# A change to a kernel

A Trainium2 kernel in raw Bass. Each change is traced through the code before it is run; then its result is given, and at the end why.

## The inputs

From the reference program:

~~~python
D_MODEL = 1024
BATCH = 1
SEQ = 256
DEPTH = 2
DEC_BATCH = 8
DEC_SEQ = 8
PAST_LEN = 2048
PAGE_SIZE = 128
HEAD_DIM = 64
N_HEADS = 8
N_KV_HEADS = 2
GROUP = N_HEADS // N_KV_HEADS
ATTN_DIM = N_HEADS * HEAD_DIM
KV_DIM = N_KV_HEADS * HEAD_DIM
WINDOW = 128
ATTN_SCALE = HEAD_DIM ** -0.5
CONV_DIM = 256
CONV_WIDTH = 3
N_MEM = 256
MEM_HEADS = 4
MEM_DIM = MEM_HEADS * HEAD_DIM
N_BRANCH = 3
IN_DIM = ATTN_DIM + 2 * KV_DIM + 3 * CONV_DIM + MEM_DIM + N_BRANCH * D_MODEL
D_FF = 2816
N_EXPERTS = 8
TOP_K = 2
N_DENSE = (DEPTH + 1) // 2
N_MOE = DEPTH // 2
ALPHA = (2 * DEPTH) ** 0.25
BETA = (8 * DEPTH) ** -0.25
LN_EPS = 1e-5
kernel_name = "hybrid_swa_sink_shortconv_memxattn_moe_deepnorm_step"
~~~

The reference program's inputs, by name, type and shape:

~~~text
x_prompt: float32 [1, 256, 1024]
x_sample: float32 [8, 8, 1024]
mem_prompt: float32 [1, 256, 1024]
cache_win_k: float32 [2, 8, 128, 2, 64]
cache_win_v: float32 [2, 8, 128, 2, 64]
cache_conv: float32 [2, 8, 2, 256]
cache_mem_k: float32 [2, 8, 256, 4, 64]
cache_mem_v: float32 [2, 8, 256, 4, 64]
w_in: float32 [2, 1024, 4864]
conv_w: float32 [2, 3, 256]
sink: float32 [2, 8]
p_attn: float32 [2, 512, 1024]
p_conv: float32 [2, 256, 1024]
p_mem: float32 [2, 256, 1024]
w_o: float32 [2, 1024, 1024]
w_mem_k: float32 [2, 1024, 256]
w_mem_v: float32 [2, 1024, 256]
ln1_g: float32 [2, 1024]
ln1_b: float32 [2, 1024]
ln2_g: float32 [2, 1024]
ln2_b: float32 [2, 1024]
ffn_w_gate: float32 [1, 1024, 2816]
ffn_w_up: float32 [1, 1024, 2816]
ffn_w_down: float32 [1, 2816, 1024]
router_w: float32 [1, 1024, 8]
router_b: float32 [1, 8]
exp_w_gate: float32 [1, 8, 1024, 2816]
exp_w_up: float32 [1, 8, 1024, 2816]
exp_w_down: float32 [1, 8, 2816, 1024]
~~~

## The kernel

This version passes the check below. Parts that the changes do not touch are left out, as marked.

~~~python
from contextlib import ExitStack
import concourse.bass as bass
from concourse import mybir
F32 = mybir.dt.float32
F32R = mybir.dt.float32r
BF16 = mybir.dt.bfloat16
I32 = mybir.dt.int32
U32 = mybir.dt.uint32
ALU = mybir.AluOpType
ACT = mybir.ActivationFunctionType
AX = mybir.AxisListType.X
P = 128
D = 1024
KD = D // P
# ... lines 15 to 18 left out
T = NP + NS
HD = 64
NEG = -1.0e30
SCALE = HD ** -0.5
ALPHA = 4 ** 0.25
# ... lines 24 to 29 stand in the diff
UNIT = 2048
RING = 6
HI_RING = 3
HALVES = (slice(0, UNIT // 2), slice(UNIT // 2, UNIT))
RING_MOE = 11
AHEAD = HI_RING - 1
# ... lines 36 to 40 left out
          + [3840 + 256 * i for i in range(4)]
          + [1792 + 256 * i for i in range(4)])
def layer_units(l):
    z = [("z", l, i) for i in range(19)]
# ... lines 45 to 51 stand in the diff
UNIT_OF = {u: n for n, u in enumerate(STREAM)}
HIDDEN = [(512 * h, min(512, FF - 512 * h)) for h in range(6)]
def matrix_units(kind, first, halves):
    units = []
    for h in range(first, first + halves):
        at, width = HIDDEN[h]
        units += [(kind, at, width, k, UNIT // width) for k in range(0, KD, UNIT // width)]
# ... lines 59 to 70 left out
MOE_FIRST = RING_MOE - 3
# ... lines 72 to 108 left out
def beside_units():
    after = {0: [], 1: [("event", "memk", 0, 0)], 3: []}
# ... lines 111 to 118 left out
    order = {"pv": 0, "event": 1, "scores": 2}
    for w in after:
        after[w].sort(key=lambda x: 3 if x[0] == "event" and x[1] != "probs" else order[x[0]])
# ... lines 122 to 127 left out
for _u in layer_units(0):
# ... lines 129 to 134 left out
    else:
        OUTS += [("wo", 2 * _u[2]), ("wo", 2 * _u[2] + 1)]
OUT_NO = {o: n for n, o in enumerate(OUTS)}
OUT_SIGNAL, _mid = {}, 0
for _k, _u in enumerate(layer_units(0)):
    _n = {"z": 2, "wo": 2, "pattn": 4, "pconv": KD, "pmem": KD}[_u[0]]
    for _m in range(_n):
        _mid += _m < _n - 1
        OUT_SIGNAL[OUTS[len(OUT_SIGNAL)]] = (_k, _m == _n - 1, _mid)
# ... lines 144 to 149 stand in the diff
        end = nc.sbuf_usable_end
        place = {"at": base}
        def at(name, shape, dt, offset):
            words = 1
            for s in shape[1:]:
                words *= s
            assert offset + 4 * words <= end, (name, offset + 4 * words - end)
            return nc.alloc_sbuf_tensor_at(name, shape, dt, offset=offset)
        def take(name, shape, dt=F32):
# ... lines 159 to 164 left out
        def sem(name):
            return ctx.enter_context(nc.semaphore(name))
        ring_at = place["at"]
        raw = [at(f"raw{s}", [P, UNIT], F32, ring_at + 4 * UNIT * s) for s in range(RING)]
        low = [at(f"low{s}", [P, UNIT], F32R, ring_at + 4 * UNIT * s) for s in range(RING)]
        place["at"] = ring_at + 4 * UNIT * RING
        high = [take(f"high{s}", [P, UNIT], F32R) for s in range(HI_RING)]
# ... lines 172 to 175 left out
        mean_of = take("mean_of", [P, P])
# ... lines 177 to 183 left out
        eps = take("eps", [P, 1])
        std_at = place["at"]
        std = take("std", [P, T])
# ... lines 187 to 198 left out
        mix_at = place["at"]
        gate = take("gate", [P, KD, T])
        sq_dense = at("sq_dense", [P, KD, T], F32, mix_at)
# ... lines 202 to 227 left out
        xstage = at("xstage", [P, 3, D], F32, mix_at)
        mstage = at("mstage", [P, 2, D], F32, mix_at + 12288)
        mTh = at("mTh", [P, KD, NP], F32R, oah_at)
        mTl = at("mTl", [P, KD, NP], F32R, oah_at + 8192)
        mtok = at("mtok", [P, 2, 2, 256], F32, mix_at + 36864)
        vstage = at("vstage", [76, P], F32, mix_at + 40960)
        hTh = at("hTh", [P, 22, T], F32R, mix_at)
# ... lines 235 to 240 stand in the diff
        xsam = take("xsam", [P, D], F32R)
        xel = take("xel", [P, KD, 2 * P], F32R)
        acc = take("acc", [P, 3, D])
# ... lines 244 to 246 left out
        ygh = take("ygh", [P, 2, D], F32R)
# ... lines 248 to 285 left out
        raw_moe = raw + [at(f"raw{s}", [P, UNIT], F32, ext_at + 4 * UNIT * (s - RING))
                         for s in range(RING, RING_MOE)]
        gain = at("gain", [P, D], F32, ring_at + 4 * UNIT)
        shift = at("shift", [P, D], F32, ring_at + 4 * UNIT + 4 * D)
        low_moe = low + [at(f"low{s}", [P, UNIT], F32R, ext_at + 4 * UNIT * (s - RING))
                         for s in range(RING, RING_MOE)]
        ps = ctx.enter_context(nc.psum_tensor("ps", [P, 8, 512], F32))
# ... lines 293 to 298 stand in the diff
        unit_done = sem("unit_done")
        zeroed = sem("zeroed")
        ld_x = [sem(f"ld_x{t}") for t in range(3)]
# ... lines 302 to 333 left out
        ld_memk = sem("ld_memk")
        ld_memv = sem("ld_memv")
        ld_wink = sem("ld_wink")
# ... lines 337 to 343 stand in the diff
        std_done = sem("std_done")
        rstd_done = sem("rstd_done")
        normed = sem("normed")
# ... lines 347 to 351 left out
        ff_h = sem("ff_h")
        ff_hi = sem("ff_hi")
        ff_lo = sem("ff_lo")
        down_mm = sem("down_mm")
# ... lines 356 to 400 left out
        START = [(bank, k % 3, 4 * (k // 3)) for k, bank in enumerate((2, 3, 4, 5, 6, 7))]
# ... lines 402 to 411 left out
        def attention_out(j):
# ... lines 413 to 422 left out
            if kind == "smem":
                for a in range(2):
                    for p in range(2):
                        h = slice(64 * a, 64 * a + 64)
                        src = ps[h, 3, 128 * p:128 * p + 128].rearrange("p (b c) -> p b c", c=32)[
# ... lines 428 to 436 left out
        def unit_source(u):
# ... lines 438 to 444 left out
            if kind == "pconv":
                return A["p_conv"][l].rearrange("(k p) n -> p k n", p=P)
            if kind == "pmem":
                return A["p_mem"][l].rearrange("(k p) n -> p k n", p=P)
            if kind == "wo":
                return A["w_o"][l].rearrange("(k p) n -> p k n", p=P)[:, :, 256 * i:256 * i + 256]
            if kind == "fg":
                return A["ffn_w_gate"][0].rearrange("(k p) n -> p k n", p=P)[:, :, 256 * i:256 * i + 256]
# ... lines 453 to 459 stand in the diff
        def _(sp):
            for t in range(2):
                sp.dma_start(xstage[:, t, :], A["x_prompt"][0, 128 * t:128 * t + 128, :]).then_inc(ld_x[t], 16)
            sp.dma_start(xstage[0:64, 2, :], A["x_sample"].rearrange("b t d -> (b t) d")).then_inc(ld_x[2], 16)
            for h in range(2):
                ks = slice(4 * h, 4 * h + 4)
                sp.dma_start(tiled(raw[0], 256)[:, ks], unit_source(STREAM[0])[:, ks]).then_inc(ld_first[h], 16)
            for n, u in enumerate(STREAM):
                if n == 0:
                    continue
                if n == 1:
                    for t in range(2):
                        sp.dma_start(mstage[:, t, :], A["mem_prompt"][0, 128 * t:128 * t + 128, :]).then_inc(ld_mem, 16)
                s = n % RING
                if n >= RING:
                    sp.wait_ge(unit_done, n - RING + 1)
                if u[0] == "pattn":
                    rows = A["p_attn"][u[1]].rearrange("(a g d) n -> a d g n", a=2, g=4)
                    for a in range(2):
                        sp.dma_start(tiled(raw[s], 512)[64 * a:64 * a + 64],
# ... lines 480 to 486 stand in the diff
                unit = EXPERT[m % NX]
                s = (m + MOE_FIRST) % RING_MOE
                if unit[0] == "d":
                    i = unit[1]
                    src = A["exp_w_down"][0][expert(e), 256 * i:256 * i + 256, :]
                    sp.dma_start(tiled(raw_moe[s], D), src.rearrange("o (k p) n -> p (o k) n", p=P)).then_inc(ld[s], 16)
                    return
                kind, at, width, k, nk = unit
                src = A["exp_w_gate" if kind == "g" else "exp_w_up"][0][expert(e), P * k:P * (k + nk), at:at + width]
                sp.dma_start(tiled(raw_moe[s], width), src.rearrange("o (k p) n -> p (o k) n", p=P)).then_inc(ld[s], 16)
            def pair_of_experts(step):
                experts = [(step * 2 + i) % NE for i in range(3)]
                for m in range(2, NPAIR + 2):
                    sp.wait_ge(unit_done, step * NPAIR + (N_DENSE - RING_MOE + m + 1))
                    expert_unit(experts[m // NX], m)
            sp.wait_ge(pv_mm, 2 * NJ)
            sp.wait_ge(tr_mm, 2 * N_EVENTS)
            for m in range(2):
                expert_unit(0, m)
            sp.wait_ge(unit_done, N_DENSE)
            sp.wait_ge(dma_mid, 16 * (8 + 20 * 2))
            for step in range(PAIRS - 1):
                pair_of_experts(step)
            sp.wait_ge(rt_total, 1)
# ... lines 511 to 513 left out
            sp.wait_ge(unit_done, total * NPAIR + (N_DENSE - RING_MOE + 5))
            for buf, name in ((gain, "ln2_g"), (shift, "ln2_b")):
                sp.dma_start(buf[:, :], A[name][1:2, :].to_broadcast([P, D])).then_inc(ld_gb, 16)
            for t, (t0, tn) in enumerate(TILES):
                sp.wait_ge(fin_cp, t + 1)
                dst = (O["y_prompt"][0, t0:t0 + tn, :] if t < 2
                       else O["y_sample"].rearrange("b t d -> (b t) d"))
                sp.dma_start(dst, yout[0:tn, t, :]).then_inc(dma_y, 16)
            sp.wait_ge(dma_y, 16 * 3)
        @block.gpsimd
        def _(pool):
            steps = [0]
            def link(ins):
                steps[0] += 1
                ins.then_inc(pchain, 1)
                pool.wait_ge(pchain, steps[0])
# ... lines 530 to 532 left out
            pool.memset(mean_of[:, :], 1.0 / D).then_inc(const, 1)
# ... lines 534 to 538 left out
            pool.memset(eps[:, :], EPS).then_inc(const, 1)
# ... lines 540 to 543 left out
            for i, name in enumerate(("ln1_g", "ln1_b", "ln2_g", "ln2_b")):
                pool.dma_start(vstage[16 * i:16 * i + 16, :],
                               A[name].rearrange("l (k p) -> (l k) p", p=P)).then_inc(ld_vec, 16)
            pool.dma_start(vstage[64:76, :], A["conv_w"].rearrange("l w (k p) -> (l w k) p", p=P)).then_inc(ld_vec, 16)
# ... lines 548 to 555 left out
            pool.wait_ge(ld[UNIT_OF[MEM_UNITS[-1]]], 16)
            load_mem_k(0, 0)
            load_mem_v(0, 0)
            for l in range(2):
                pool.dma_start(sink_p[:, l, :], A["sink"][l:l + 1, :].to_broadcast([P, 8])).then_inc(ld_const, 16)
                for kv in range(2):
                    for b in range(4):
                        pool.dma_start(
                            sink_s[32 * b:32 * b + 32, l, kv:kv + 1],
                            A["sink"][l, 4 * kv:4 * kv + 4].unsqueeze(1).to_broadcast([4, 8]).unsqueeze(2)
                        ).then_inc(ld_const, 16)
            for i, (buf, name) in enumerate(((mtok, "mem_k_prompt"), (mv, "mem_v_prompt"))):
                for l in range(2):
                    pool.wait_ge(mem_cp, 2 * i + l + 1)
# ... lines 570 to 579 stand in the diff
                if l == 0:
                    for c in range(2):
                        for name, out in (("cache_win_k", "win_k_sample"), ("cache_win_v", "win_v_sample")):
                            pool.dma_start(O[out][c, :, 0:P - TS].rearrange("b j h d -> b (j h d)"),
                                           A[name][c, :, TS:P].rearrange("b j h d -> b (j h d)")).then_inc(dma_out, 16)
# ... lines 585 to 587 left out
                pool.dma_start(wstage[:, :, :], A["cache_win_k"][l].rearrange("b j h d -> j b (h d)")).then_inc(ld_wink, 16)
# ... lines 589 to 591 left out
                pool.dma_start(win_v[:, :, :], A["cache_win_v"][l].rearrange("b j h d -> j b (h d)")).then_inc(ld_winv, 16)
# ... lines 593 to 600 left out
                pool.dma_start(O["conv_prompt"][l, 0], uout[0:2, :]).then_inc(dma_mid, 16)
                pool.dma_start(O["conv_sample"][l].rearrange("b r c -> (b r) c"), uout[2:18, :]).then_inc(dma_mid, 16)
                if l == 0:
                    pool.wait_ge(tr_mm, e0 + EVENT_NO[("wink", 0, 0)] + 1)
# ... lines 605 to 610 stand in the diff
            pool.dma_start(rb[:, :], A["router_b"][0:1, :].rearrange("o e -> e o")).then_inc(ld_const, 16)
            link(pool.memset(ones[:, :], 1.0))
            link(pool.memset(slot[:, :, :].bitcast(F32), 0.0))
            link(pool.memset(ygh[:, :, :].bitcast(F32), 0.0))
# ... lines 615 to 624 left out
        def _(act):
            def hi(n):
                if n >= N_DENSE:
                    hi_moe(0, n - N_DENSE)
                    return
# ... lines 630 to 636 stand in the diff
                act.wait_ge(unit_done, step * NPAIR + (N_DENSE + m - HI_RING + 1))
                act.activation(high[(N_DENSE + m) % HI_RING][:, :], raw_moe[s][:, :], ACT.Copy).then_inc(hi_done, 1)
            def start_part(k):
                act.wait_ge(start_tr, k + 1)
                bank, t, f = START[k]
                t0, tn = TILES[t]
                src = ps[:, bank, :].rearrange("p (f t) -> p f t", t=P)[:, :, 0:tn]
                act.activation((xh if k < X_STARTS else mTh)[:, f:f + 4, t0:t0 + tn], src, ACT.Copy).then_inc(start_hi, 1)
            for h, done in ((0, first_hi), (1, hi_done)):
# ... lines 646 to 648 left out
                act.activation(high[0][:, HALVES[h]], raw[0][:, HALVES[h]], ACT.Copy).then_inc(done, 1)
            hi(1)
            act.wait_ge(const, CONSTS)
            def memory():
                for k in range(X_STARTS, len(START)):
                    start_part(k)
                for n, u in enumerate(MEM_UNITS):
                    hi(UNIT_OF[u] + AHEAD)
                    if n in (1, 2):
                        l = n - 1
                        act.wait_ge(mkT_tr, l + 1)
                        act.activation(mkT[:, l, :, :], ps[:, 4 + l, :].rearrange("p (a m) -> p a m", m=256),
                                       ACT.Copy).then_inc(mkT_cp, 1)
            def event_copy(l, e):
                kind, g, r = e
                act.wait_ge(tr_mm, l * N_EVENTS + EVENT_NO[e] + 1)
                if kind == "memk":
                    act.activation(mem_kT[:, 2 * r:2 * r + 2, :, :],
                                   ps_tr[:, :, :].rearrange("p b (a m) -> p b a m", m=256), ACT.Copy).then_inc(tr_cp, 1)
                elif kind == "kvtok":
# ... lines 669 to 672 left out
                    act.activation(uext[:, :, NP + 2:].rearrange("p f (b t) -> p f b t", t=TS + 2)[:, :, :, 0:2],
                                   ps_tr[:, 0, 384:416].rearrange("p (f b r) -> p f b r", f=2, r=2),
                                   ACT.Copy).then_inc(tr_cp, 1)
# ... lines 676 to 693 left out
            def exps(l, j):
# ... lines 695 to 703 left out
                for g in range(n):
                    src, scale = (sc, 1.0) if win else (ps_sc, SCALE)
                    last = act.activation(sc[:, g, 0:w], src[:, g, 0:w], ACT.Exp, bias=small[:, 8 + g:9 + g],
                                          scale=scale, accum_out=small[:, 16 + g:17 + g])
# ... lines 708 to 715 left out
            def z_copy(l, f):
                n = l * len(OUTS) + OUT_NO[("z", f)]
                wait_out(act, l, ("z", f))
                src = ps[:, n % 3, 0:T]
# ... lines 720 to 730 left out
                elif f < 2:
# ... lines 732 to 734 left out
                    for a in range(2):
                        h = slice(64 * a, 64 * a + 64)
                        last = act.activation(qm_diag[h, p, :, (2 * p + a) * 8:(2 * p + a) * 8 + 8],
                                              src[h, NP:T].rearrange("p (b t) -> p b t", t=8), ACT.Copy)
                else:
                    g = (f - 14) % 8
                    if f >= 22:
                        act.wait_ge(merge_done, l * len(MERGES)
# ... lines 743 to 758 stand in the diff
                    out, done = (xh, xh_done) if split else (x, x_done)
                    act.activation(out[:, f, :], sq[:, f, :], ACT.Identity, scale=g, bias=b).then_inc(done, 1)
            def mixer(l):
                units = layer_units(l)
                for i, u in enumerate(units):
                    n = UNIT_OF[u]
                    hi(n + AHEAD)
                    if u[0] == "z":
                        z_copy(l, 2 * u[2])
                        z_copy(l, 2 * u[2] + 1)
                        if u[2] == 7:
                            act.wait_ge(conv_done, l + 1)
                            act.activation(och[:, :, :], hbc[:, 4:6, :], ACT.Copy).then_inc(och_done, 1)
# ... lines 772 to 778 left out
                        else:
                            exps(l, work[1])
                    if u[0] == "pattn":
# ... lines 782 to 787 stand in the diff
                for half in range(2):
                    hi(UNIT_OF[("fg" if half == 0 else "fu", 0, i)] + AHEAD)
                    if half == 0 and i >= 1:
                        act.wait_ge(ff_h, i)
                        act.activation(hTh[:, 2 * i - 2:2 * i, :], hfull[:, (i - 1) % 2, :, :], ACT.Copy).then_inc(ff_hi, 1)
                    if half == 1:
                        act.wait_ge(unit_done, UNIT_OF[("fg", 0, i)] + 1)
                        if i >= 2:
                            act.wait_ge(ff_h, i - 1)
# ... lines 797 to 804 stand in the diff
            def xtok_hi(k):
                t, half = k % 3, slice(512 * (k // 3), 512 * (k // 3) + 512)
                act.wait_ge(xt_mm, k + 1)
                if t < 2:
                    act.activation(xtokh[:, t, half], ps[:, XT_BANK[k], :], ACT.Copy).then_inc(xt_hi, 1)
                else:
                    act.activation(xsam[:, half], ps[:, XT_BANK[k], :], ACT.Copy).then_inc(xt_hi, 1)
            def gathered(first, c, bank=7):
                act.wait_ge(gath_mm, first + (c + 1))
                act.activation(xeh[:, 2 * c:2 * c + 2, :], ps[:, bank, :].rearrange("p (f s) -> p f s", s=2 * P),
                               ACT.Copy).then_inc(xe_hi, 1)
            def hidden_hi(at, h):
                tiles = HIDDEN[h][1] // P
                act.wait_ge(e_tr, at + (h + 1))
                act.activation(heh[:, HID_TILE[h]:HID_TILE[h] + tiles, :],
                               ps[:, 6, 0:P * tiles].rearrange("p (f s) -> p f s", s=P), ACT.Copy).then_inc(e_hi, 1)
            act.wait_ge(rt_mm, 1)
            act.wait_ge(ld_const, CONST_LOADS + 32)
            act.activation(logitT[:, :], ps[0:NE, 0, 0:T], ACT.Identity, bias=rb[:, 0:1]).then_inc(rt_bias, 1)
# ... lines 824 to 827 left out
            def residual(k):
                half = slice(512 * (k // 3), 512 * (k // 3) + 512)
                act.wait_ge(xt_lo, k + 1)
                act.activation(acc[:, k % 3, half], ps[:, XT_BANK[k], :], ACT.Copy, scale=ALPHA).then_inc(acc_cp, 1)
# ... lines 832 to 838 left out
            act.activation(row_f[:, 2:3], eps[:, 0:1], ACT.Copy).then_inc(e_silu, 1)
            def pair_of_experts(step):
                act.activation(row_f[:, 3:4], eps[:, 0:1], ACT.Silu)
                for m in range(NPAIR):
# ... lines 843 to 852 left out
                    if n == NX - 1:
                        act.wait_ge(unit_done, step * NPAIR + (N_DENSE + m + 1))
                        act.wait_ge(slot_cp, step * 3 + 3)
                        act.activation(ygh[:, j, :], ps[:, 0:2, :].rearrange("p b n -> p (b n)"), ACT.Copy,
                                       scale=gs[:, j:j + 1]).then_inc(y_hi, 1)
# ... lines 858 to 864 left out
            def total_of(t):
                act.wait_ge(acc_done, 2 * t + 2)
                act.activation(yout[:, t, :], acc[:, t, :], ACT.Copy, accum_out=stat[:, t, 0:1]).then_inc(sum_done, 1)
            def deviation(t):
# ... lines 869 to 872 left out
                act.activation(stat[:, t, 3:4], stat[:, t, 2:3], ACT.Sqrt, scale=1.0 / D, bias=eps[:, 0:1]).then_inc(sdev_done, 1)
# ... lines 874 to 880 left out
        def _(dve):
            links = [0]
            def link(ins):
                links[0] += 1
                ins.then_inc(chain, 1)
                dve.wait_ge(chain, links[0])
            def lo_moe(step, m):
                s = (m + MOE_FIRST) % RING_MOE
                dve.wait_ge(hi_done, step * NPAIR + (N_DENSE + m + 1))
                dve.tensor_tensor(low_moe[s][:, :], raw_moe[s][:, :],
                                  high[(N_DENSE + m) % HI_RING][:, :].bitcast(F32), ALU.subtract).then_inc(lo_done, 1)
            def lo(n):
                if n >= N_DENSE:
# ... lines 894 to 901 stand in the diff
                src = ps[:, bank, :].rearrange("p (f t) -> p f t", t=P)[:, :, 0:tn]
                high_part, low_part = (xh, xl) if k < X_STARTS else (mTh, mTl)
                dve.wait_ge(start_hi, k + 1)
                dve.tensor_tensor(low_part[:, f:f + 4, t0:t0 + tn], src,
                                  high_part[:, f:f + 4, t0:t0 + tn].bitcast(F32), ALU.subtract).then_inc(start_lo, 1)
            for h, (before_it, done) in enumerate(((first_hi, first_lo), (hi_done, lo_done))):
# ... lines 908 to 910 left out
                dve.tensor_tensor(low[0][:, HALVES[h]], raw[0][:, HALVES[h]],
                                  high[0][:, HALVES[h]].bitcast(F32), ALU.subtract).then_inc(done, 1)
            lo(1)
            def memory():
                for k in range(X_STARTS, len(START)):
                    start_part(k)
                for n, u in enumerate(MEM_UNITS):
                    lo(UNIT_OF[u] + AHEAD)
                    dve.wait_ge(unit_done, UNIT_OF[u] + 1)
# ... lines 920 to 930 left out
            for bg in range(2):
                first, last_key = row_f[:, 2:3], row_f[:, 3:4]
# ... lines 933 to 989 left out
            def conv(l):
# ... lines 991 to 1006 left out
                dve.tensor_tensor(c_gate[:, :, :], c_gate[:, :, :], b_gate, ALU.mult).then_inc(conv_done, 1)
# ... lines 1008 to 1012 left out
            def merge(l, kind, f):
                n = l * len(OUTS) + OUT_NO[(kind, f)]
                wait_out(dve, l, (kind, f))
                if kind == "pconv":
                    dve.scalar_tensor_tensor(merged[:, f, :], gate[:, f, :], 1.0, ps[:, n % 3, 0:T],
                                             ALU.add, ALU.mult).then_inc(merge_done, 1)
                else:
                    link(dve.scalar_tensor_tensor(gate[:, f, :], gate[:, f, :], 1.0, ps[:, n % 3, 0:T], ALU.add, ALU.mult))
                    dve.tensor_tensor(merged[:, f, :], merged[:, f, :], gate[:, f, :], ALU.add).then_inc(merge_done, 1)
            def merged_lo(l, f):
# ... lines 1023 to 1043 stand in the diff
                        dve.wait_ge(xh_done, KD * L + f)
                        dve.tensor_tensor(xl[:, f - 1, :], x[:, f - 1, :], xh[:, f - 1, :].bitcast(F32),
                                          ALU.subtract).then_inc(xl_done, 1)
                    if vec is not None and f < KD:
                        dve.wait_ge(normed, KD * L + f + 1)
                        dve.tensor_scalar(x[:, f, :], sq[:, f, :], vecs[:, vec + f:vec + f + 1],
                                          vecs[:, vec + 16 + f:vec + 17 + f], ALU.mult, ALU.add).then_inc(x_new, 1)
            def mixer(l):
                pending = None
                for i, u in enumerate(layer_units(l)):
# ... lines 1054 to 1072 left out
                    if u == ("z", l, 8):
                        dve.wait_ge(och_done, l + 1)
                        dve.tensor_tensor(ocl[:, :, :], hbc[:, 4:6, :], och[:, :, :].bitcast(F32), ALU.subtract).then_inc(ocl_done, 1)
# ... lines 1076 to 1081 left out
                    for work in SLOTS.get(i, ()):
                        if work[0] == "pv":
                            o_low(l, work[1])
                        elif work[0] == "scores":
# ... lines 1086 to 1091 stand in the diff
            layer_norm(0, 0)
            def ffn_low(i):
                dve.wait_ge(ff_hi, i + 1)
                dve.tensor_tensor(hTl[:, 2 * i:2 * i + 2, :], hfull[:, i % 2, :, :],
                                  hTh[:, 2 * i:2 * i + 2, :].bitcast(F32), ALU.subtract).then_inc(ff_lo, 1)
            for i in range(NBLK):
                lo(UNIT_OF[("fg", 0, i)] + AHEAD)
                if i >= 1:
                    ffn_low(i - 1)
                lo(UNIT_OF[("fu", 0, i)] + AHEAD)
                dve.wait_ge(ff_silu, i + 1)
                dve.wait_ge(unit_done, UNIT_OF[("fu", 0, i)] + 1)
                if i >= 2:
                    dve.wait_ge(ff_lo, i - 1)
# ... lines 1106 to 1119 stand in the diff
            dve.wait_ge(x_done, KD)
            dve.memset(pos[:, :, :], 1.0e6)
            dve.memset(gates[:, :, :], 0.0)
            def xtok_lo(k):
                t, half = k % 3, slice(512 * (k // 3), 512 * (k // 3) + 512)
                dve.wait_ge(xt_hi, k + 1)
                if t < 2:
                    dve.tensor_tensor(xtokl[:, t, half], ps[:, XT_BANK[k], :], xtokh[:, t, half].bitcast(F32),
                                      ALU.subtract).then_inc(xt_lo, 1)
                else:
                    dve.tensor_tensor(xsam[64:128, half], ps[64:128, XT_BANK[k], :], xsam[64:128, half].bitcast(F32),
                                      ALU.subtract).then_inc(xt_lo, 1)
# ... lines 1132 to 1136 left out
            dve.tensor_tensor(pair[:, :, 0:1], top[:, :, 1:2], top[:, :, 0:1], ALU.subtract).then_inc(rt_diff, 1)
# ... lines 1138 to 1251 left out
            def centre(t):
                dve.wait_ge(mean_done, t + 1)
                dve.scalar_tensor_tensor(yout[:, t, :], acc[:, t, :], stat[:, t, 1:2], gain[:, :], ALU.add, ALU.mult
                                         ).then_inc(fin_g, 1)
# ... lines 1256 to 1276 left out
        def _(pe):
            def product(out, wh, wl, ah, al, first, last):
                pe.matmul(out, wh, ah, start=first, stop=False)
                pe.matmul(out, wl, ah, start=False, stop=False)
                return pe.matmul(out, wh, al, start=False, stop=last)
# ... lines 1282 to 1284 left out
            def start_part(k):
                bank, t, f0 = START[k]
# ... lines 1287 to 1296 left out
            def memory():
# ... lines 1298 to 1301 left out
                for n, u in enumerate(MEM_UNITS):
                    wh, wl = weights(UNIT_OF[u])
# ... lines 1304 to 1441 left out
            def free_bank(l, q):
# ... lines 1443 to 1445 left out
                if kind == "z":
                    pe.wait_ge(z_cp, l * 38 + f + 1)
                elif kind == "wo":
# ... lines 1449 to 1454 stand in the diff
                    if n == 0:
                        pe.wait_ge(first_lo, 1)
                        wh, wl = high[0], low[0]
                    else:
                        wh, wl = weights(n)
                    if u[0] in ("z", "wo"):
# ... lines 1461 to 1474 left out
                    if side_by_side:
                        qs = [OUT_NO[tile] for tile in tiles]
                        for k in range(KD):
                            if n == 0 and k % 4 == 0:
                                pe.wait_ge(start_lo, 3 * (k // 4) + 3)
                            if n == 0 and k == KD // 2:
                                pe.wait_ge(lo_done, 1)
# ... lines 1482 to 1493 left out
                    for m, tile in enumerate(() if side_by_side else tiles):
                        q = OUT_NO[tile]
                        free_bank(l, q)
                        for k in range(kn):
                            c = slice(width * k + 128 * m, width * k + 128 * m + 128)
                            last = product(ps[:, (l * len(OUTS) + q) % 3, 0:T], wh[:, c], wl[:, c],
# ... lines 1500 to 1505 stand in the diff
                    for work in SLOTS.get(i, ()):
                        if work[0] == "pv":
                            values(l, work[1])
                        elif work[0] == "event":
# ... lines 1510 to 1533 stand in the diff
                    wh, wl = weights(n)
                    if i >= 2 and half == 0:
                        pe.wait_ge(ff_h, i - 1)
                    order = [(m, k) for m in range(2) for k in range(KD)]
                    if i == 0 and half == 0:
                        order.sort(key=lambda mk: mk[1])
                    for m, k in order:
                        if i == 0 and half == 0 and m == 0:
                            pe.wait_ge(xl_done, k + 1)
                        c = slice(256 * k + 128 * m, 256 * k + 128 * m + 128)
# ... lines 1544 to 1566 stand in the diff
                last = pe.matmul(ps[0:NE, 0, 0:T], rw[:, k, :], x[:, k, :], start=k == 0, stop=k == KD - 1)
            last.then_inc(rt_mm, 1)
            def turn(bank, cols, columns, tn, eye):
                last = pe.transpose(ps[0:tn, bank, cols], columns, eye)
                if tn < P:
                    last = pe.matmul(ps[tn:P, bank, cols], columns, eye, start=True, stop=True)
# ... lines 1573 to 1596 left out
            def gather(c, bank=7):
                for f in range(2):
                    cols = slice(P * (2 * c + f), P * (2 * c + f) + P)
# ... lines 1600 to 1628 left out
            def pair_of_experts(step):
                for m in range(NPAIR):
# ... lines 1631 to 1634 left out
                    wh, wl = high[(N_DENSE + m) % HI_RING], low_moe[(m + MOE_FIRST) % RING_MOE]
# ... lines 1636 to 1649 left out
                    else:
                        kind, col, width, k0, nk = unit
# ... lines 1652 to 1731 left out
def kernel(**inputs):
# ... lines 1733 to 1737 left out
    arrays, A, O = {}, {}, {}
    for name in _INS:
        a = _np.ascontiguousarray(inputs[name])
        arrays[f"in_{name}_dram"] = a
        A[name] = nc.dram_tensor(f"in_{name}_dram", a.shape, _mybir.dt.from_np(a.dtype), kind="ExternalInput").ap()
    for name, shape in _OUTS:
        O[name] = nc.dram_tensor(f"out_{name}_dram", shape, _mybir.dt.float32, kind="ExternalOutput").ap()
# ... lines 1745 to 1747 left out
~~~

## The check

Each version is built for the chip and then run in the instruction-level simulator with its race detector on. The run must end, and the outputs must be finite and agree with the reference within bounds. A version can fail by a data race, a semaphore race, a deadlock, NaN or inf, wrong values, a read of memory that it has not written, or a refusal by the build. The simulator fills memory that was never written with NaN and refuses most reads of bytes that still belong to an earlier tile.

## Change 1, to the kernel above

~~~diff
--- before.py
+++ after.py
@@ -24,6 +24,9 @@
 EPS = 1e-5
 FF = 2816
 NBLK = FF // 256
+KF = FF // P
+DOWN_K = ((0, 8), (8, 16), (16, KF))
+NDOWN = 4 * len(DOWN_K)
 NE = 8
 ROUNDS = 3
 PAIRS = NE // 2
@@ -45,7 +48,7 @@
     return (z[0:11] + [("pconv", l, 0)] + z[11:15] + [("pmem", l, 0)] + z[15:19]
             + [("pattn", l, i) for i in range(2)] + [("wo", l, i) for i in range(4)])
 def ffn_units():
-    return [(k, 0, i) for i in range(NBLK) for k in ("fg", "fu")] + [("fd", 0, i) for i in range(NBLK)]
+    return [(k, 0, i) for i in range(NBLK) for k in ("fg", "fu")] + [("fd", 0, i) for i in range(NDOWN)]
 MEM_UNITS = [(k, l, 0) for k in ("mk", "mv") for l in range(2)]
 STREAM = layer_units(0)[:1] + MEM_UNITS + layer_units(0)[1:] + ffn_units() + layer_units(1)
 N_DENSE = len(STREAM)
@@ -144,6 +147,9 @@
 OUT_MIDS = _mid
 MERGES = [o for o in OUTS if o[0] in ("pconv", "pmem", "pattn")]
 MERGE_NO = {o: n for n, o in enumerate(MERGES)}
+def columns(n):
+    kind, _, i = STREAM[n]
+    return slice(0, 256 * (DOWN_K[i % 3][1] - DOWN_K[i % 3][0]) if kind == "fd" else UNIT)
 def build_trunk(nc, A, O):
     with ExitStack() as ctx:
         base = (nc.sbuf_base + 63) // 64 * 64
@@ -235,6 +241,10 @@
         hTl = at("hTl", [P, 22, T], F32R, mix_at + 4 * 22 * T)
         silu = at("silu", [P, 2, 2, T], F32, mix_at + 8 * 22 * T)
         hfull = at("hfull", [P, 2, 2, T], F32, mix_at + 8 * 22 * T + 16 * T)
+        stats_at = (mix_at + 4 * KD * T, mix_at + 8 * 22 * T)
+        stats = [at(f"stats{i}", [P, 7, T], F32, stats_at[i]) for i in range(2)]
+        S1, S2, SQ, SHIFT, MU = 0, 1, 2, 4, 5
+        MUSQ = 6
         place["at"] = scratch_at
         xtokh = take("xtokh", [P, 2, D], F32R)
         xtokl = take("xtokl", [P, 2, D], F32R)
@@ -293,6 +303,7 @@
         ps_sc = ps[:, 4:6, :].rearrange("p b (s w) -> p (b s) w", w=256)
         ps_tr = ps[:, 6:8, :]
         MEAN, VAR = 4, 5
+        DOWN_BANK = (4, 5, 6, 7, 0, 1, 2, 3)
         ld = [sem(f"loaded{s}") for s in range(RING_MOE)]
         hi_done = sem("hi_done")
         lo_done = sem("lo_done")
@@ -337,7 +348,16 @@
         ld_winv = sem("ld_winv")
         ld_conv = sem("ld_conv")
         resid = sem("resid")
+        first_mm = sem("first_mm")
+        first_cp = sem("first_cp")
+        shifted = sem("shifted")
+        ahead = sem("ahead")
+        summed = sem("summed")
+        sq_summed = sem("sq_summed")
         mean_mm = sem("mean_mm")
+        mean_cp = sem("mean_cp")
+        musq_done = sem("musq_done")
+        var_done = sem("var_done")
         centered = sem("centered")
         squared = sem("squared")
         var_mm = sem("var_mm")
@@ -453,7 +473,8 @@
             if kind == "fu":
                 return A["ffn_w_up"][0].rearrange("(k p) n -> p k n", p=P)[:, :, 256 * i:256 * i + 256]
             assert kind == "fd"
-            return A["ffn_w_down"][0][256 * i:256 * i + 256, :].rearrange("(k p) n -> p k n", p=P)
+            k0, k1 = DOWN_K[i % 3]
+            return A["ffn_w_down"][0][P * k0:P * k1, 256 * (i // 3):256 * (i // 3) + 256].rearrange("(k p) n -> p k n", p=P)
         def tiled(buf, width):
             return buf[:, :].rearrange("p (k n) -> p k n", n=width)
         @block.sync
@@ -480,7 +501,7 @@
                                      rows[a, :, :, 512 * u[2]:512 * u[2] + 512]).then_inc(ld[s], 16)
                 else:
                     src = unit_source(u)
-                    sp.dma_start(tiled(raw[s], src.shape[2]), src).then_inc(ld[s], 16)
+                    sp.dma_start(tiled(raw[s], src.shape[2])[:, 0:src.shape[1]], src).then_inc(ld[s], 16)
             def expert(e):
                 return slice(e, e + 1) if isinstance(e, int) else bass.ds(e, 1)
             def expert_unit(e, m):
@@ -570,10 +591,30 @@
                     for t in range(2):
                         pool.dma_start(O[name][l, 0, 128 * t:128 * t + 128].rearrange("m h d -> m (h d)"),
                                        buf[:, l, t, :]).then_inc(dma_mid, 16)
+            def sums(L):
+                st = stats[L % 2]
+                for f in range(1, KD - 1):
+                    if f == 1:
+                        pool.wait_ge(shifted, 2 * L + 2)
+                    else:
+                        pool.wait_ge(resid, KD * L + f + 1)
+                        pool.wait_ge(summed, 6 * L + f - 1)
+                        pool.wait_ge(sq_summed, 6 * L + f - 1)
+                    pool.tensor_tensor(st[:, S1, :], x[:, 0, :] if f == 1 else st[:, S1, :], x[:, f, :], ALU.add
+                                       ).then_inc(summed, 1)
+                    pool.wait_ge(squared, KD * L + f + 1)
+                    pool.tensor_tensor(st[:, S2, :], st[:, SQ if f == 1 else S2, :], st[:, SQ + f % 2, :], ALU.add
+                                       ).then_inc(sq_summed, 1)
+            def centre(L):
+                pool.wait_ge(mean_cp, L + 1)
+                for f in range(KD):
+                    pool.tensor_tensor(x[:, f, :], x[:, f, :], stats[L % 2][:, MU, :], ALU.subtract).then_inc(centered, 1)
             for l in range(2):
                 e0, j0 = l * N_EVENTS, l * NJ
                 if l == 1:
-                    pool.wait_ge(unit_done, UNIT_OF[("fd", 0, NBLK - 1)] + 1)
+                    sums(1)
+                    centre(1)
+                    pool.wait_ge(unit_done, UNIT_OF[("fd", 0, NDOWN - 1)] + 1)
                     pool.memset(qm_diag[:, :, :, :], 0.0).then_inc(zeroed, 1)
                     pool.memset(uext[:, :, :], 0.0).then_inc(zeroed, 1)
                 pool.dma_start(ustage[:, :], A["cache_conv"][l].rearrange("b r c -> (b r) c")).then_inc(ld_conv, 16)
@@ -605,6 +646,8 @@
                     load_mem_k(1, 0)
                     pool.wait_ge(pv_mm, j0 + 4)
                     load_mem_v(1, 0)
+                sums(2 * l)
+                centre(2 * l)
                 pool.wait_ge(dma_mid, 16 * (8 + 20 * (l + 1)))
             pool.wait_ge(unit_done, N_DENSE)
             pool.dma_start(rw[:, :, :], A["router_w"][0].rearrange("(k p) e -> p k e", p=P)).then_inc(ld_const, 16)
@@ -630,7 +673,7 @@
                 act.wait_ge(ld[n % RING], LD_VALUE[n])
                 if n >= HI_RING:
                     act.wait_ge(unit_done, n - HI_RING + 1)
-                act.activation(high[n % HI_RING][:, :], raw[n % RING][:, :], ACT.Copy).then_inc(hi_done, 1)
+                act.activation(high[n % HI_RING][:, columns(n)], raw[n % RING][:, columns(n)], ACT.Copy).then_inc(hi_done, 1)
             def hi_moe(step, m):
                 s = (m + MOE_FIRST) % RING_MOE
                 act.wait_ge(ld[s], step * LDX_STEP + (LD_BASE[s] + 16 * (m // RING_MOE + 1)))
@@ -743,16 +786,27 @@
                                     + MERGE_NO[("pconv" if f < 30 else "pmem", g)] + 1)
                     last = act.activation(gate[:, g, :], src, ACT.Tanh, scale=0.5)
                 last.then_inc(z_cp, 1)
+            def first_mean(L):
+                act.wait_ge(first_mm, L + 1)
+                act.activation(stats[L % 2][:, SHIFT, :], ps[:, MEAN, 0:T], ACT.Copy, scale=4.0).then_inc(first_cp, 1)
+            def square(L, f):
+                if f < 2:
+                    act.wait_ge(shifted, 2 * L + f + 1)
+                else:
+                    act.wait_ge(resid, KD * L + f + 1)
+                    act.wait_ge(sq_summed, 6 * L + max(f - 2, 1))
+                act.activation(stats[L % 2][:, SQ + f % 2, :], x[:, f, :], ACT.Square).then_inc(squared, 1)
             def layer_norm(L, split, vec):
                 sq = sq_dense
                 if L in (0, 2):
                     act.wait_ge(dma_mid, 16 * (8 + 20 * (L // 2 + 1)))
                 act.activation(row_f[:, 2:3], eps[:, 0:1], ACT.Sqrt)
-                for f in range(KD):
-                    act.wait_ge(centered, KD * L + f + 1)
-                    act.activation(sq[:, f, :], x[:, f, :], ACT.Square).then_inc(squared, 1)
-                act.wait_ge(var_mm, KD * L + KD)
-                act.activation(std[:, :], ps[:, VAR, 0:T], ACT.Sqrt, bias=eps[:, 0:1]).then_inc(std_done, 1)
+                square(L, KD - 2)
+                square(L, KD - 1)
+                act.wait_ge(mean_mm, L + 1)
+                act.activation(stats[L % 2][:, MUSQ, :], ps[:, MEAN, 0:T], ACT.Square).then_inc(musq_done, 1)
+                act.wait_ge(var_done, L + 1)
+                act.activation(std[:, :], std[:, :], ACT.Sqrt, bias=eps[:, 0:1]).then_inc(std_done, 1)
                 for f in range(KD):
                     act.wait_ge(normed, KD * L + f + 1)
                     g, b = vecs[:, vec + f:vec + f + 1], vecs[:, vec + 16 + f:vec + 17 + f]
@@ -782,6 +836,11 @@
                         for f in range(4 * u[2], 4 * u[2] + 4):
                             act.wait_ge(merge_done, l * len(MERGES) + MERGE_NO[("pattn", f)] + 1)
                             act.activation(xh[:, f, :], merged[:, f, :], ACT.Copy, scale=0.5).then_inc(mh_done, 1)
+                    if u[0] == "wo" and u[2] >= 1:
+                        if u[2] == 1:
+                            first_mean(2 * l)
+                        square(2 * l, 2 * u[2] - 2)
+                        square(2 * l, 2 * u[2] - 1)
             mixer(0)
             layer_norm(0, True, 0)
             for i in range(NBLK):
@@ -797,8 +856,13 @@
                         act.activation(silu[:, i % 2, :, :], ps[:, 4 * (i % 2):4 * (i % 2) + 2, 0:T], ACT.Silu).then_inc(ff_silu, 1)
             act.wait_ge(ff_h, NBLK)
             act.activation(hTh[:, 2 * NBLK - 2:2 * NBLK, :], hfull[:, (NBLK - 1) % 2, :, :], ACT.Copy).then_inc(ff_hi, 1)
-            for i in range(NBLK):
+            for i in range(NDOWN):
                 hi(UNIT_OF[("fd", 0, i)] + AHEAD)
+                if i >= 3 and i % 3 == 0:
+                    if i == 3:
+                        first_mean(1)
+                    square(1, 2 * (i // 3) - 2)
+                    square(1, 2 * (i // 3) - 1)
             layer_norm(1, True, 32)
             mixer(1)
             layer_norm(2, False, 8)
@@ -894,8 +958,9 @@
                     lo_moe(0, n - N_DENSE)
                     return
                 dve.wait_ge(hi_done, n + 1)
-                dve.tensor_tensor(low[n % RING][:, :], raw[n % RING][:, :],
-                                  high[n % HI_RING][:, :].bitcast(F32), ALU.subtract).then_inc(lo_done, 1)
+                cols = columns(n)
+                dve.tensor_tensor(low[n % RING][:, cols], raw[n % RING][:, cols],
+                                  high[n % HI_RING][:, cols].bitcast(F32), ALU.subtract).then_inc(lo_done, 1)
             def start_part(k):
                 bank, t, f = START[k]
                 t0, tn = TILES[t]
@@ -1023,21 +1088,37 @@
                 dve.wait_ge(mh_done, KD * l + f + 1)
                 dve.scalar_tensor_tensor(xl[:, f, :], merged[:, f, :], 0.5, xh[:, f, :].bitcast(F32),
                                          ALU.mult, ALU.subtract).then_inc(ml_done, 1)
+            def shift_first(L):
+                dve.wait_ge(first_cp, L + 1)
+                for f in range(2):
+                    dve.tensor_tensor(x[:, f, :], x[:, f, :], stats[L % 2][:, SHIFT, :], ALU.subtract).then_inc(shifted, 1)
+            def shift_ahead(L, f):
+                dve.scalar_tensor_tensor(x[:, f, :], x[:, f, :], ALPHA, stats[L % 2][:, SHIFT, :], ALU.mult, ALU.subtract
+                                         ).then_inc(ahead, 1)
+            def add_out(L, f, out):
+                if f < 2:
+                    dve.scalar_tensor_tensor(x[:, f, :], x[:, f, :], ALPHA, out, ALU.mult, ALU.add).then_inc(resid, 1)
+                else:
+                    dve.wait_ge(ahead, 6 * L + f - 1)
+                    dve.tensor_tensor(x[:, f, :], x[:, f, :], out, ALU.add).then_inc(resid, 1)
             def residual(l, f):
                 n = l * len(OUTS) + OUT_NO[("wo", f)]
                 wait_out(dve, l, ("wo", f))
-                dve.scalar_tensor_tensor(x[:, f, :], x[:, f, :], ALPHA, ps[:, n % 3, 0:T],
-                                         ALU.mult, ALU.add).then_inc(resid, 1)
+                add_out(2 * l, f, ps[:, n % 3, 0:T])
             def layer_norm(L, vec):
                 dve.wait_ge(mean_mm, L + 1)
-                for f in range(KD):
-                    dve.tensor_tensor(x[:, f, :], x[:, f, :], ps[:, MEAN, 0:T], ALU.subtract).then_inc(centered, 1)
+                st = stats[L % 2]
+                dve.tensor_copy(st[:, MU, :], ps[:, MEAN, 0:T]).then_inc(mean_cp, 1)
+                dve.wait_ge(musq_done, L + 1)
+                dve.wait_ge(var_mm, L + 1)
+                dve.tensor_tensor(std[:, :], ps[:, VAR, 0:T], st[:, MUSQ, :], ALU.subtract).then_inc(var_done, 1)
                 dve.wait_ge(std_done, L + 1)
                 dve.reciprocal(std[:, :], std[:, :]).then_inc(rstd_done, 1)
                 dve.wait_ge(rstd_done, L + 1)
                 sq = sq_dense
                 for f in range(KD + 1):
                     if f < KD:
+                        dve.wait_ge(centered, KD * L + f + 1)
                         dve.tensor_tensor(sq[:, f, :], x[:, f, :], std[:, :], ALU.mult).then_inc(normed, 1)
                     if vec is not None and f >= 1:
                         dve.wait_ge(x_new, KD * L + f)
@@ -1086,6 +1167,11 @@
                             scores(l, work[1])
                             pending = work[1]
                     if u[0] == "wo":
+                        if u[2] == 1:
+                            shift_first(2 * l)
+                        if u[2] >= 1:
+                            shift_ahead(2 * l, 2 * u[2])
+                            shift_ahead(2 * l, 2 * u[2] + 1)
                         residual(l, 2 * u[2])
                         residual(l, 2 * u[2] + 1)
             mixer(0)
@@ -1106,14 +1192,19 @@
                 dve.tensor_tensor(hfull[:, i % 2, :, :], silu[:, i % 2, :, :],
                                   ps[:, 4 * (i % 2) + 2:4 * (i % 2) + 4, 0:T], ALU.mult).then_inc(ff_h, 1)
             ffn_low(NBLK - 1)
-            for i in range(NBLK):
+            for i in range(NDOWN):
                 lo(UNIT_OF[("fd", 0, i)] + AHEAD)
-            for k, f in enumerate((4, 5, 6, 7, 0, 1, 2, 3)):
-                if k < KD - 1:
-                    dve.wait_ge(down_mm, k + 1)
-                else:
-                    dve.wait_ge(unit_done, UNIT_OF[("fd", 0, NBLK - 1)] + 1)
-                dve.scalar_tensor_tensor(x[:, f, :], x[:, f, :], ALPHA, ps[:, f, 0:T], ALU.mult, ALU.add).then_inc(resid, 1)
+                p, part = divmod(i, 3)
+                if part == 0 and p >= 1:
+                    if p == 1:
+                        shift_first(1)
+                    shift_ahead(1, 2 * p)
+                    shift_ahead(1, 2 * p + 1)
+                if part == 2:
+                    dve.wait_ge(down_mm, p + 1)
+                    add_out(1, 2 * p, ps[:, DOWN_BANK[2 * p], 0:T])
+                    dve.wait_ge(unit_done, UNIT_OF[("fd", 0, i)] + 1)
+                    add_out(1, 2 * p + 1, ps[:, DOWN_BANK[2 * p + 1], 0:T])
             layer_norm(1, 32)
             mixer(1)
             layer_norm(2, None)
@@ -1449,6 +1540,23 @@
                     pe.wait_ge(resid, 16 * l + f + 1)
                 else:
                     pe.wait_ge(merge_done, l * len(MERGES) + MERGE_NO[(kind, f)] + 1)
+            def mean_tile(bank, tile, first, last):
+                return pe.matmul(ps[:, bank, 0:T], mean_of[:, :], tile, start=first, stop=last)
+            def first_mean(L):
+                pe.wait_ge(resid, KD * L + 2)
+                for f in range(2):
+                    last = mean_tile(MEAN, x[:, f, :], f == 0, f == 1)
+                last.then_inc(first_mm, 1)
+            def layer_norm(L):
+                st, f = stats[L % 2], KD - 1
+                pe.wait_ge(summed, 6 * L + 6)
+                mean_tile(MEAN, st[:, S1, :], True, False)
+                pe.wait_ge(sq_summed, 6 * L + 6)
+                mean_tile(VAR, st[:, S2, :], True, False)
+                pe.wait_ge(resid, KD * L + KD)
+                mean_tile(MEAN, x[:, f, :], False, True).then_inc(mean_mm, 1)
+                pe.wait_ge(squared, KD * L + KD)
+                mean_tile(VAR, st[:, SQ + f % 2, :], False, True).then_inc(var_mm, 1)
             def mixer(l):
                 for i, u in enumerate(layer_units(l)):
                     n = UNIT_OF[u]
@@ -1500,6 +1608,8 @@
                                            ah[:, k, :], al[:, k, :], k == 0, k == kn - 1)
                         if m < len(tiles) - 1:
                             last.then_inc(out_mm, 1)
+                        if m == 0 and u == ("wo", l, 1):
+                            first_mean(2 * l)
                     last.then_inc(unit_done, 1)
                     if n == 0:
                         memory()
@@ -1510,24 +1620,9 @@
                             event(l, work[1:])
                         else:
                             scores(l, work[1])
-            def mean_tile(f, first, last):
-                return pe.matmul(ps[:, MEAN, 0:T], mean_of[:, :], x[:, f, :], start=first, stop=last)
-            def variance(L):
-                sq = sq_dense
-                for f in range(KD):
-                    pe.wait_ge(squared, KD * L + f + 1)
-                    pe.matmul(ps[:, VAR, 0:T], mean_of[:, :], sq[:, f, :], start=f == 0, stop=f == KD - 1
-                              ).then_inc(var_mm, 1)
-            def layer_norm(L, order):
-                for k, f in enumerate(order):
-                    pe.wait_ge(resid, KD * L + k + 1)
-                    last = mean_tile(f, k == 0, k == KD - 1)
-                last.then_inc(mean_mm, 1)
-                variance(L)
-            DOWN = (4, 5, 6, 7, 0, 1, 2, 3)
             pe.wait_ge(const, CONSTS)
             mixer(0)
-            layer_norm(0, range(KD))
+            layer_norm(0)
             for i in range(NBLK):
                 for half, kind in enumerate(("fg", "fu")):
                     n = UNIT_OF[(kind, 0, i)]
@@ -1544,23 +1639,26 @@
                         last = product(ps[:, 4 * (i % 2) + 2 * half + m, 0:T], wh[:, c], wl[:, c],
                                        xh[:, k, :], xl[:, k, :], k == 0, k == KD - 1)
                     last.then_inc(unit_done, 1)
-            for i in range(NBLK):
+            for i in range(NDOWN):
                 n = UNIT_OF[("fd", 0, i)]
                 wh, wl = weights(n)
-                pe.wait_ge(ff_lo, i + 1)
-                for k in range(2):
-                    for f in DOWN:
-                        if i == 0 and k == 0 and f in (4, 0):
-                            pe.wait_ge(ff_h, NBLK - 1 if f == 4 else NBLK)
-                        c = slice(D * k + 128 * f, D * k + 128 * f + 128)
-                        last = product(ps[:, f, 0:T], wh[:, c], wl[:, c], hTh[:, 2 * i + k, :], hTl[:, 2 * i + k, :],
-                                       i == 0 and k == 0, i == NBLK - 1 and k == 1)
-                        if i == NBLK - 1 and k == 1 and f != DOWN[-1]:
-                            last.then_inc(down_mm, 1)
+                p, (k0, k1) = i // 3, DOWN_K[i % 3]
+                pe.wait_ge(ff_lo, k1 // 2)
+                if i % 3 == 0 and p in (0, 2):
+                    pe.wait_ge(ff_h, NBLK - 1 if p == 0 else NBLK)
+                for f in (2 * p, 2 * p + 1):
+                    for k in range(k0, k1):
+                        c = slice(256 * (k - k0) + 128 * (f % 2), 256 * (k - k0) + 128 * (f % 2) + 128)
+                        last = product(ps[:, DOWN_BANK[f], 0:T], wh[:, c], wl[:, c], hTh[:, k, :], hTl[:, k, :],
+                                       k == 0, k == KF - 1)
+                    if f % 2 == 0 and k1 == KF:
+                        last.then_inc(down_mm, 1)
+                    if i == 3 and f % 2 == 0:
+                        first_mean(1)
                 last.then_inc(unit_done, 1)
-            layer_norm(1, DOWN)
+            layer_norm(1)
             mixer(1)
-            layer_norm(2, range(KD))
+            layer_norm(2)
             pe.wait_ge(ld_const, CONST_LOADS + 32)
             for k in range(KD):
                 pe.wait_ge(x_done, k + 1)
~~~

### Trace

1. The hunks in diff order.
 - Constants: `KF`=22, `DOWN_K`, `NDOWN`=12. `ffn_units` has 12 `fd` units instead of 11, so `N_DENSE` goes from 91 to 92. `columns(n)` gives 2048 or 1536 columns.
 - SBUF: `stats[0]` at mix_at+10240 and `stats[1]` at mix_at+56320, 8960 bytes each, over mixer, `silu` and `hfull` space.
 - Semaphores: `first_mm`, `first_cp`, `shifted`, `ahead`, `summed`, `sq_summed`, `mean_cp`, `musq_done`, `var_done`. `DOWN_BANK` is added.
 - SP: `fd` loads become column blocks, with a partial tile for six k tiles.
 - Pool: `sums` and `centre` work in SBUF.
 - ACT: `first_mean` and `square`; `layer_norm` now squares the mean from PSUM.
 - DVE: shifts, `add_out`, copy of the mean, variance by subtraction, and a new down loop.
 - PE: `first_mean`, a short `layer_norm`, down by column pairs.

2. Does the down unit fit and load correctly? Parts have 8, 8 and 6 k tiles of 256 columns. `tiled(raw[s], 256)[:, 0:6]` receives 1536 columns. ACT and DVE convert `columns(n)`, the same 1536. PE reads `256*(k-k0)+128*(f%2)`, at most 256*5+128+128=1536. No unwritten column is read.

3. Does N_DENSE=92 break the expert ring? The `high` index is `(N_DENSE + m) % HI_RING` on both the writing and reading sides. Expert slots start at 8 whatever N_DENSE is, and from m=2 on SP waits for `unit_done` at N_DENSE. The ring stays consistent.

4. Down, PE. Unit 0 waits `ff_lo` 4 (tiles 0-7), unit 1 waits 8, unit 2 waits 11, so k up to 21 is written. Banks 4,5 (p=0) and 6,7 (p=1) follow `ff_h` 10, which frees block 9. Banks 0-3 (p=2,3) follow `ff_h` 11. A group starts at k==0 and stops at k==21, one group per bank. `down_mm` rises once per p at even f, to 4, and DVE waits p+1. The counts agree.

5. Can the down loop deadlock at i=3? DVE at i=2 does `lo(fd4)` and then waits for fd2, adding x0 and x1 (`resid` 10). PE runs fd3 with weights from DVE's i=1, then `first_mean(1)` waits `resid` 8+2=10. ACT at i=3 does `hi(fd5)`, whose wait is fd2 done, then waits `first_mm` 2. DVE at i=3 does `lo(fd5)`, waits `first_cp` 2, and shifts. ACT squares after `shifted` 3 and 4. A middle trip, i=6: ACT does `hi(fd8)` first, then `square(1,2)` needs `resid` 11 and `sq_summed` 7. DVE supplied `resid` at i=5, and Pool supplied the sum after `squared` 10. The last trip, i=11: `down_mm` 4, then `unit_done` of fd11. There is no cycle.

6. Is `SHIFT` over `hfull` safe? It is written after fd3's first matmuls, and PE had waited `ff_lo` 11 at fd2, so every `hfull` read is over. `silu` bytes are dead by `ff_h` 11 likewise.

7. Mixer, l=0. `wo` 1 with m==0 runs `first_mean(0)` after `resid` 2, which DVE gave at `wo` 0. DVE at `wo` 1 waits `first_cp` 1, shifts x0 and x1, then does ahead 2 and 3. `add_out` f=2 waits `ahead` 1 and f=7 waits 6. For L=2 the base is 12. `free_bank` waits `resid` 16*l+f+1, still eight per norm. Whether `wo` can be `side_by_side`, which would skip `first_mean`, is decided in lines left out.

8. Ping-pong of the squares. f=2 and f=3 wait `sq_summed` 6L+1, where Pool's first add consumed both slots. f=4 waits 6L+2 and f=7 waits 6L+5, each the consumer of the slot being overwritten. Pool's running sums wait on their own earlier result, which the Trainium skill's GPSIMD reference requires only across cores; it is satisfied anyway. Pool operands are all SBUF, so they are legal.

9. Is the value right? The mean over two tiles with 1/1024, times 4.0, is the mean of 256 channels. All eight tiles lose the same shift, six through `x*ALPHA - shift + out`. S1 holds tiles 0-6 and PE adds x7; S2 holds squares 0-6 and PE adds square 7. Variance is E[x²]−mu², with eps added in the Sqrt. The shift keeps cancellation small.

10. Aliasing of `stats[1]` with mixer buffers. After `centre(1)` Pool clears `qm_diag` and `uext` and starts loads, while `MUSQ` and the last square may still be read. The placements are left out, so this stays open.

11. Who reads bank `MEAN`=4 after the final matmul? ACT: `act.wait_ge(mean_mm, L + 1)`, then `act.activation(stats[L % 2][:, MUSQ, :], ps[:, MEAN, 0:T], ACT.Square)`. DVE: `dve.wait_ge(mean_mm, L + 1)`, then `dve.tensor_copy(st[:, MU, :], ps[:, MEAN, 0:T]).then_inc(mean_cp, 1)`. Does anything order these two? `mean_cp` is waited on by Pool only. `musq_done` is waited on by DVE after its copy, not before. ACT's last wait before the Square is `mean_mm` itself. So both engines may read bank 4, all quadrants, at once.

12. Is read against read harmless? The Trainium skill's PSUM page says any two engines on one bank and quadrant collide, ScalarE-read with VectorE-read included, with wrong data. The older code had only DVE reading the mean. Elsewhere, `residual(k)` on ACT waits `xt_lo`, DVE's reader of that same bank, and `xtok_lo` waits `xt_hi`. Those pairs are serialised; this one is not.

13. Do they overlap in time? ACT squares x7 after `resid` 8, while PE runs the fp32 mean matmul after the same `resid`. Both engines are then near or at the `mean_mm` wait and are released by one increment. Overlap is likely already at L=0.

14. Other PSUM neighbours. VAR (bank 5) is read by DVE alone after `var_mm`. The first mean in bank 4 is read by ACT alone, and the next start on bank 4 follows `summed`, hence `shifted` and `first_cp`. These close.

15. Weighing. Counts, rings and arithmetic hold. The one fault in printed lines is the unordered ACT and DVE read of bank 4, met first in the L=0 norm. The hidden aliasing of `stats[1]` stays open. The forecast is a PSUM bank conflict; the doubt is whether the detector reports two reads.

Verdict before the run: it fails with a data race (chance of passing: 35 in 100).

### Result

The version failed with a data race.

~~~text
PsumBankConflict: PSUM bank conflict (core 0): Activation READ(ps) and the earlier DVE READ(ps) both use PSUM bank 4, partitions 0-31, and nothing orders them: the earlier instruction is DVE instruction #225 and engine Activation is only synchronized with DVE instructions through #224.
Prior Instruction I-4256 : DVE TensorCopy wait:S[mean_mm]>=1 out=[dt.float32@stats0_121_set+1600:[[2240, 128], [1, 320]]] in=[dt.float32@ps_set+2048:[[4096, 128], [1, 320]]]  update:S[mean_cp]++1
Current Instruction I-1929 : ACT Activation wait:S[mean_mm]>=1 out=[dt.float32@stats0_121_set+1920:[[2240, 128], [1, 320]]] in=[dt.float32@ps_set+2048:[[4096, 128], [1, 320]], 0, 1, 0] func=ActivationFunctionType.Square  update:S[musq_done]++1
~~~

## Trying a fix

Step 11 found it: DVE TensorCopy I-4256 and ACT Square I-1929 both wait only for `mean_mm` 1 and read bank 4. The repair here orders one read behind the other. Waiting for the copy's existing `mean_cp` suffices, since DVE already awaits `musq_done` afterwards.

~~~diff
--- before.py
+++ after.py
@@ -804,5 +804,5 @@
                 square(L, KD - 2)
                 square(L, KD - 1)
-                act.wait_ge(mean_mm, L + 1)
+                act.wait_ge(mean_cp, L + 1)
                 act.activation(stats[L % 2][:, MUSQ, :], ps[:, MEAN, 0:T], ACT.Square).then_inc(musq_done, 1)
                 act.wait_ge(var_done, L + 1)
~~~

`mean_cp` reaches L+1 only when DVE's copy is complete, and the copy follows `mean_mm`, so ACT is ordered behind both PE and DVE. The copy needs nothing from ACT's Square, so no cycle arises, and no count or space changes. What remains is step 10's question: Pool's clearing after `centre(1)` may touch `MUSQ` or the squares in `stats[1]`, depending on left-out placements. That risk is moderate. Chance of passing: 74 in 100.

The patched version failed with a data race.

~~~text
RaceCondition: Single-core race (core 0)
WRITE(x_64) without proper synchronization with prior op READ(x_64) which is Activation instruction #191, but this WRITE is only synchronized with Activation instructions through #190.
Prior Instruction I-1927 : ACT Activation wait:S[sq_summed]>=5 out=[dt.float32@stats0_121_set+960:[[2240, 128], [1, 320]]] in=[dt.float32@x_64_set+2240:[[2560, 128], [1, 320]], 0, 1, 0] func=ActivationFunctionType.Square  update:S[squared]++1
Current Instruction I-1393 :  PL TensorTensor out=[dt.float32@x_64_set+2240:[[2560, 128], [1, 320]]] in=[dt.float32@x_64_set+2240:[[2560, 128], [1, 320]], dt.float32@stats0_121_set+1600:[[2240, 128], [1, 320]]] op=AluOpType.subtract  update:S[centered]++1
~~~

### A second try, on top of the first

The first fault is gone, and one that it hid now shows. Pool's `centre` writes `x` at +2240, which is 7*320, so tile 7. ACT instruction #191 is `square(L, 7)`, which reads that tile; the wait for `sq_summed` 5 places it in norm 0. `sums` stops at f=6 and waits for `squared` 7 at most, while the eighth increment goes only to PE. `mean_cp` follows `mean_mm`, which needs `resid` 8 but not that square. Norms 1 and 2 have the same gap. The repair must put the last square before `centre`. `var_done` does: it follows `var_mm`, which follows `squared` 8, and also `musq_done`, hence the copy. It further covers the last uses of `MUSQ` and the square slots before Pool clears buffers that likely overlap `stats[1]`.

~~~diff
--- before.py
+++ after.py
@@ -607,5 +607,5 @@
                                        ).then_inc(sq_summed, 1)
             def centre(L):
-                pool.wait_ge(mean_cp, L + 1)
+                pool.wait_ge(var_done, L + 1)
                 for f in range(KD):
                     pool.tensor_tensor(x[:, f, :], x[:, f, :], stats[L % 2][:, MU, :], ALU.subtract).then_inc(centered, 1)
~~~

Pool now starts centring after every square, both closing matmuls and DVE's variance subtraction. `MU` is ready too, because `musq_done` follows `mean_cp`. `var_done` rises once per norm and needs nothing from `centre`; DVE waits for `centered` only later, so no cycle appears. Centring stays on Pool. The remaining risk is a third hidden fault, such as left-out placements over `stats` or a left-out reader of `x`. Chance of passing: 77 in 100.

The patched version passed the check.

The pass confirms both orders in the simulator; the patched version was not run on a chip. The two tries together cure both races, but the second adds more order than its race needed. Every tile now waits for `var_done`, so centring no longer overlaps the variance work, though only tile 7 needed `squared` 8. A wait for `squared` 8L+8 before that tile, beside `mean_cp`, would be narrower. It would not order Pool's clearing after norm 1 behind the last reads of `MUSQ` and of the last square. The first forecast's "What remains is step 10's question" was false: tile 7 remained too. The `stats[1]` benefit guesses at left-out placements and is not proven.

## Why change 1 failed

The deciding rule for the first fault is in the message: two engines must not use one bank and quadrant when nothing orders them, two reads included; by the Trainium skill's PSUM page such accesses collide when they come at the same time. The page measured error 1004 and mostly wrong data for ScalarE-read with VectorE-read, so a chip would be harmed whenever the reads overlap. This kernel's overlap on a chip is not run. Before the change DVE alone read the mean.

The second fault falls under the rule that an in-place write must be ordered after every other engine's read of the old value in those bytes. Before the change ACT's square waited for `centered`, so it came after the centring write; the change squares first and centres afterwards.

The trace in hindsight. The forecast was right, by the real cause; steps 11 and 12 decided it. Step 15 is false: "The one fault in printed lines". A second one stands there, and the first try's run showed it on tile 7 of `x`, in the L=0 norm. The other counts recompute. The result settles that the detector reports two reads. The doubts of steps 7 and 10 rested on left-out lines. The patched version keeps the `first_mean` call and the layout and passes. Its `var_done` wait also holds back Pool's clearing after norm 1, so the runs do not settle whether the aliasing of `stats[1]` would race without that wait.

To carry over. When a statistic left in PSUM gains a reader on a second engine, check that something orders the two reads wherever they share a bank and a quadrant. When an in-place update stops feeding the square and instead follows it, check that it waits for the last square as well as for the mean.
